# A change to a kernel

A Trainium2 kernel in Tile. Each change is traced through the code before it is run; then its result is given, and at the end why.

## The inputs

From the reference program:

~~~python
D_MODEL = 1024
BATCH = 1
SEQ = 1024
DEPTH = 1
N_MEM = 256
SB_HEADS = 8
SB_HEAD_DIM = 64
SB_WIDTH = SB_HEADS * SB_HEAD_DIM
ML_HEADS = 4
ML_HEAD_DIM = 128
ML_WIDTH = ML_HEADS * ML_HEAD_DIM
ML_CONV = 4
ML_CHUNK = 128
XA_HEADS = 4
XA_HEAD_DIM = 128
XA_WIDTH = XA_HEADS * XA_HEAD_DIM
N_BRANCH = 3
D_FF = 2816
FF_CONV = 3
Q_BLOCK = 128
EPS = 1e-6
IN_SIZES = (SB_WIDTH, SB_WIDTH, SB_WIDTH, ML_WIDTH, ML_WIDTH, ML_WIDTH, ML_WIDTH,
            ML_HEADS, ML_HEADS, XA_WIDTH, N_BRANCH * D_MODEL)
IN_TOTAL = sum(IN_SIZES)
kernel_name = 'stickbreak_mlstm_memxattn_convffn_hybrid'
_drawn_inputs = setup_inputs
def setup_inputs(seed: int = 0) -> dict:
    key = jax.random.key(seed)
    ks = jax.random.split(key, 24)
    def nrm(k, shape, scale):
        return jax.random.normal(k, shape, jnp.float32) * scale
    def gain(k, shape):
        return 1.0 + 0.02 * jax.random.normal(k, shape, jnp.float32)
    return {
        'x': nrm(ks[0], (BATCH, SEQ, D_MODEL), 1.0),
        'mem': nrm(ks[1], (BATCH, N_MEM, D_MODEL), 1.0),
        'g_mix': gain(ks[2], (DEPTH, D_MODEL)),
        'w_in': nrm(ks[3], (DEPTH, D_MODEL, IN_TOTAL), D_MODEL ** -0.5),
        'ml_conv_w': nrm(ks[4], (DEPTH, ML_CONV, 2 * ML_WIDTH), ML_CONV ** -0.5),
        'ml_conv_b': nrm(ks[5], (DEPTH, 2 * ML_WIDTH), 0.01),
        'ml_b_i': nrm(ks[6], (DEPTH, ML_HEADS), 0.1),
        'ml_b_f': jnp.linspace(3.0, 6.0, ML_HEADS, dtype=jnp.float32)[None, :] + nrm(ks[7], (DEPTH, ML_HEADS), 0.1),
        'ml_g_out': gain(ks[8], (DEPTH, ML_HEADS, ML_HEAD_DIM)),
        'g_mem': gain(ks[9], (DEPTH, D_MODEL)),
        'w_mem_kv': nrm(ks[10], (DEPTH, D_MODEL, 2 * XA_WIDTH), D_MODEL ** -0.5),
        'xa_g_q': gain(ks[11], (DEPTH, XA_HEAD_DIM)),
        'xa_g_k': gain(ks[12], (DEPTH, XA_HEAD_DIM)),
        'w_sb_out': nrm(ks[13], (DEPTH, SB_WIDTH, D_MODEL), SB_WIDTH ** -0.5),
        'w_ml_out': nrm(ks[14], (DEPTH, ML_WIDTH, D_MODEL), ML_WIDTH ** -0.5),
        'w_xa_out': nrm(ks[15], (DEPTH, XA_WIDTH, D_MODEL), XA_WIDTH ** -0.5),
        'w_o': nrm(ks[16], (DEPTH, D_MODEL, D_MODEL), D_MODEL ** -0.5),
        'g_ffn': gain(ks[17], (DEPTH, D_MODEL)),
        'w_up': nrm(ks[18], (DEPTH, D_MODEL, 2 * D_FF), D_MODEL ** -0.5),
        'ff_conv_w': nrm(ks[19], (DEPTH, FF_CONV, 2 * D_FF), FF_CONV ** -0.5),
        'ff_conv_b': nrm(ks[20], (DEPTH, 2 * D_FF), 0.01),
        'w_down': nrm(ks[21], (DEPTH, D_FF, D_MODEL), D_FF ** -0.5),
    }
def setup_inputs(seed=0):
    import zlib
    import numpy as np
    out = dict(_drawn_inputs(seed))
    spreads = {}
    factors = {'g_mix': 4.01,
     'ml_conv_b': 64.0,
     'ml_b_i': 200.0,
     'ml_g_out': 96.2,
     'g_mem': 8.0,
     'xa_g_q': 8.0,
     'xa_g_k': 8.0,
     'g_ffn': 13.711,
     'ff_conv_b': 27.327}
    for name, (base, spread) in spreads.items():
        noise = np.random.default_rng([zlib.crc32(name.encode()), seed]).standard_normal(out[name].shape)
        drawn = base * np.exp(spread * noise) if base else spread * noise
        out[name] = __import__('jax').numpy.asarray(drawn.astype(out[name].dtype))
    for name, factor in factors.items():
        out[name] = (out[name] * factor).astype(out[name].dtype)
    return out
~~~

## The kernel

This version passes the check below.

~~~python
import math
from contextlib import ExitStack
import concourse.bass as bass
import concourse.tile as tile
from concourse import mybir
from concourse.masks import make_identity
from concourse._compat import with_exitstack
F32 = mybir.dt.float32
F32R = mybir.dt.float32r
AF = mybir.ActivationFunctionType
ALU = mybir.AluOpType
AX = mybir.AxisListType
PSUM = bass.MemoryType.PSUM
DRAM = bass.MemoryType.DRAM
P = 128
D = 1024
S = 1024
HALF = 512
KT = D // P
NMEM = 256
SBH, SBD = 8, 64
MLH, MLD = 4, 128
XAH, XAD = 4, 128
DFF = 2816
NF = DFF // P
NCH = S // P
EPS = 1e-6
NEG = -1.0
C_GMIX, C_GMEM, C_GFFN, C_CW, C_CB, C_GOUT, C_GQ, C_GK, C_FW, C_FB, C_BI, C_BF, C_END = (
    0, 8, 16, 24, 56, 64, 68, 69, 70, 202, 246, 247, 248)
T_SBQ, T_SBK, T_MLQ, T_MLK, T_MLO, T_XAQ, T_GATE = 0, 4, 8, 12, 16, 20, 24
@with_exitstack
def tile_hybrid_layer(ctx: ExitStack, tc: tile.TileContext, xT, memT, vecs, w_t, w_n, w_kv, w_if,
                      w_br, w_o, w_up, w_dn, outT):
    nc = tc.nc
    const = ctx.enter_context(tc.tile_pool(name="const", bufs=1))
    sb = ctx.enter_context(tc.tile_pool(name="sb", bufs=1))
    ps = ctx.enter_context(tc.tile_pool(name="ps", bufs=2, space=PSUM))
    dr = ctx.enter_context(tc.tile_pool(name="dr", bufs=1, space=DRAM))
    uid = [0]
    def nm(s):
        uid[0] += 1
        return f"{s}_{uid[0]}"
    BUFS = {"h": 16, "pg": 16, "sf": 4, "xk": 1, "xv": 1, "raw": 2, "whi": 2, "wlo": 2, "hf": 8,
            "mw": 8, "sm": 24}
    def T(shape, tag, dt=F32, bufs=None):
        return sb.tile(shape, dt, tag=tag, name=nm(tag), bufs=bufs or BUFS[tag])
    def page(tag="pg", dt=F32):
        return T([P, S], tag, dt)
    def half(dt=F32):
        return T([P, HALF], "hf", dt)
    def small(n, p=P):
        return T([p, n], "sm")
    def bank(tag):
        return ps.tile([P, HALF], F32, tag=tag, name=nm("ps_" + tag), bufs=2)
    def dtile(shape, name):
        return dr.tile(shape, F32, tag=name, name=name)
    def hs(h):
        return slice(h * HALF, (h + 1) * HALF)
    def ts(t):
        return slice(t * P, (t + 1) * P)
    ident = const.tile([P, P], F32, tag="ident", name="ident")
    make_identity(nc, ident)
    ones = const.tile([P, P], F32, tag="ones", name="ones")
    nc.vector.memset(ones, 1.0)
    nhalf = const.tile([P, 8], F32, tag="nhalf", name="nhalf")
    nc.vector.memset(nhalf, -0.5)
    vec = const.tile([P, C_END], F32, tag="vec", name="vec")
    def col(i, n=1):
        return vec[:, i:i + n]
    def split(src, hi, lo, eng=None):
        nc.scalar.activation(hi, src, AF.Copy)
        (eng or nc.vector).tensor_sub(lo, src, hi.bitcast(F32))
    def wsplit(src, tag=None):
        raw = T([P, S], "raw")
        nc.sync.dma_start(raw, src)
        hi = T([P, S], tag or "whi", F32R)
        lo = T([P, S], tag or "wlo", F32R)
        split(raw, hi, lo)
        return hi, lo
    def mm3(out, lh, ll, rh, rl, start, stop):
        nc.tensor.matmul(out, lh, rh, start=start, stop=False)
        nc.tensor.matmul(out, lh, rl, start=False, stop=False)
        nc.tensor.matmul(out, ll, rh, start=False, stop=stop)
    def rstd_cols(ps_cols, n, width):
        c = small(8)[:, :n]
        nc.vector.tensor_scalar(c, ps_cols, 1.0 / width, EPS, op0=ALU.mult, op1=ALU.add)
        r = small(8)[:, :n]
        nc.gpsimd.tensor_tensor(r, c, nhalf[:, :n], op=ALU.pow)
        return r
    def rstd_rows(acc, n):
        nt = n // P
        pc = bank("tr")
        for t in range(nt):
            nc.tensor.matmul(pc[:, t:t + 1], acc[:, ts(t)], ones[:, :1], start=True, stop=True)
        r = rstd_cols(pc[:, :nt], nt, D)
        dg = half()
        for t in range(nt):
            nc.vector.tensor_scalar(dg[:, ts(t)], ident, r[:, t:t + 1], None, op0=ALU.mult)
        pb = bank("tr")
        nc.tensor.matmul(pb[:, :n], ones, dg[:, :n], start=True, stop=True)
        return pb[:, :n]
    def norm_split(src, g, rows, hi, lo):
        n = src.shape[-1]
        t = half()[:, :n]
        nc.vector.scalar_tensor_tensor(t, src, g, rows, op0=ALU.mult, op1=ALU.mult)
        split(t, hi, lo)
    nc.sync.dma_start(vec, vecs)
    mraw = [page() for _ in range(2)]
    for i in range(2):
        nc.sync.dma_start(mraw[i].rearrange("p (k m) -> p k m", k=4),
                          memT[4 * i:4 * i + 4].rearrange("k p m -> p k m"))
    msq = [page() for _ in range(2)]
    for i in range(2):
        nc.scalar.activation(msq[i], mraw[i], AF.Square)
    nc.vector.tensor_add(msq[0], msq[0], msq[1])
    nc.vector.tensor_add(msq[0][:, :512], msq[0][:, :512], msq[0][:, 512:])
    nc.vector.tensor_add(msq[0][:, :256], msq[0][:, :256], msq[0][:, 256:512])
    mrow = rstd_rows(msq[0][:, :NMEM], NMEM)
    mh = [page(dt=F32R) for _ in range(2)]
    ml = [page(dt=F32R) for _ in range(2)]
    for k in range(KT):
        c = slice((k % 4) * NMEM, (k % 4 + 1) * NMEM)
        norm_split(mraw[k // 4][:, c], col(C_GMEM + k), mrow, mh[k // 4][:, c], ml[k // 4][:, c])
    gqk = const.tile([P, 1], F32, tag="gqk", name="gqk")
    nc.vector.tensor_mul(gqk, col(C_GQ), col(C_GK))
    xk = T([P, XAH, NMEM], "xk", bufs=1)
    xv = T([P, 2, XAH * XAD], "xv", bufs=1)
    for which in range(2):
        pm = [bank("pj") for _ in range(2)]
        for b in range(4):
            wh, wl = wsplit(w_kv[which, b])
            for m in range(2):
                for kk in range(2):
                    k = 2 * b + kk
                    c = slice((k % 4) * NMEM + m * P, (k % 4) * NMEM + (m + 1) * P)
                    mm3(pm[m], mh[k // 4][:, c], ml[k // 4][:, c], wh[:, hs(kk)], wl[:, hs(kk)],
                        k == 0, k == KT - 1)
        for m in range(2):
            if which == 1:
                nc.scalar.activation(xv[:, m, :], pm[m], AF.Copy)
                continue
            ss = small(8)
            junk = half()
            for h in range(XAH):
                nc.scalar.activation(junk[:, ts(h)], pm[m][:, ts(h)], AF.Square,
                                     accum_out=ss[:, h:h + 1])
            r = rstd_cols(ss[:, :XAH], XAH, XAD)
            kn = half()
            for h in range(XAH):
                nc.vector.tensor_scalar(kn[:, ts(h)], pm[m][:, ts(h)], r[:, h:h + 1], None, op0=ALU.mult)
            pt = bank("tr")
            for h in range(XAH):
                nc.tensor.transpose(pt[:, ts(h)], kn[:, ts(h)], ident)
            nc.vector.tensor_scalar(xk[:, :, ts(m)], pt.rearrange("p (h m) -> p h m", h=XAH),
                                    gqk, None, op0=ALU.mult)
    hh = [page("h", F32R) for _ in range(KT)]
    hl = [page("h", F32R) for _ in range(KT)]
    for h in (1, 0):
        xr = []
        for i in range(4):
            t = page()
            nc.sync.dma_start(t.rearrange("p (k r) -> p k r", k=2),
                              xT[2 * i:2 * i + 2, :, hs(h)].rearrange("k p r -> p k r"))
            xr.append(t)
        acc = page()
        nc.scalar.activation(acc, xr[0], AF.Square)
        for i in range(1, 4):
            sq = page()
            nc.scalar.activation(sq, xr[i], AF.Square)
            nc.vector.tensor_add(acc, acc, sq)
        nc.vector.tensor_add(acc[:, :HALF], acc[:, :HALF], acc[:, HALF:])
        rows = rstd_rows(acc[:, :HALF], HALF)
        for k in range(KT):
            norm_split(xr[k // 2][:, hs(k % 2)], col(C_GMIX + k), rows, hh[k][:, hs(h)], hl[k][:, hs(h)])
    def proj(src, rh, rl, consume, halves=(1, 0), tag="pj"):
        wh, wl = wsplit(src)
        for h in halves:
            p = bank(tag() if callable(tag) else tag)
            for k in range(KT):
                mm3(p, wh[:, ts(k)], wl[:, ts(k)], rh[k][:, hs(h)], rl[k][:, hs(h)], k == 0, k == KT - 1)
            consume(h, p)
    def proj_in(i, consume):
        proj(w_t[i], hh, hl, consume)
    def proj_nat(which, consume):
        ws = [wsplit(w_n[which, b], "pg") for b in range(4)]
        for t in range(NCH - 1, -1, -1):
            p = bank("pj")
            for k in range(KT):
                wh, wl = ws[k // 2]
                mm3(p, hh[k][:, ts(t)], hl[k][:, ts(t)], wh[:, hs(k % 2)], wl[:, hs(k % 2)],
                    k == 0, k == KT - 1)
            consume(t, p)
    def sb_qk(p):
        qs = [page(dt=F32R) for _ in range(2)]
        ks = [page(dt=F32R) for _ in range(2)]
        kl = page(dt=F32R)
        A, B = slice(0, 64), slice(64, 128)
        def eq(h, b):
            c = hs(h)
            nc.scalar.activation(qs[0][A, c], b[A], AF.Copy)
            nc.scalar.activation(qs[1][B, c], b[B], AF.Copy)
            nc.vector.tensor_sub(qs[0][B, c], b[A], qs[0][A, c].bitcast(F32))
            nc.vector.tensor_sub(qs[1][A, c], b[B], qs[1][B, c].bitcast(F32))
        def ek(h, b):
            c = hs(h)
            nc.scalar.activation(ks[0][A, c], b[A], AF.Copy)
            nc.scalar.activation(ks[1][B, c], b[B], AF.Copy)
            nc.scalar.activation(ks[0][B, c], b[A], AF.Copy)
            nc.scalar.activation(ks[1][A, c], b[B], AF.Copy)
            nc.vector.tensor_sub(kl[A, c], b[A], ks[0][A, c].bitcast(F32))
            nc.vector.tensor_sub(kl[B, c], b[B], ks[1][B, c].bitcast(F32))
        proj_in(T_SBQ + p, eq)
        proj_in(T_SBK + p, ek)
        return qs, ks, kl
    y_d = [dtile([4, P, S], f"y{b}_d") for b in range(3)]
    def store_y(b, j, h, src_ps):
        t = half()
        nc.scalar.activation(t, src_ps, AF.Copy)
        nc.sync.dma_start(y_d[b][j, :, hs(h)], t)
    def sb_attn(p, st):
        qs, ks, kl = st
        pv = None
        for rb in range(NCH - 1, -1, -1):
            n = (NCH - rb) * P
            nb = n // P
            if rb % 4 == 3:
                pv = bank("pv")
            sg, F = [], []
            for a in range(2):
                g, f = page("sf"), page("sf")
                for o in range(0, n, HALF):
                    w = min(HALF, n - o)
                    z = bank("z")
                    c = slice(rb * P + o, rb * P + o + w)
                    nc.tensor.matmul(z[:, :w], qs[a][:, ts(rb)], ks[a][:, c], start=True, stop=False)
                    q = slice(64 * a, 64 * a + 64)
                    nc.tensor.matmul(z[:, :w], qs[a][q, ts(rb)], kl[q, c], start=False, stop=True)
                    nc.scalar.activation(f[:, o:o + w], z[:, :w], AF.Sigmoid, scale=-0.125)
                    nc.scalar.activation(g[:, o:o + w], z[:, :w], AF.Sigmoid, scale=0.125)
                nc.gpsimd.affine_select(out=f[:, :P], in_=f[:, :P], pattern=[[1, P]], compare_op=ALU.is_gt,
                                        fill=1.0, base=0, channel_multiplier=-1)
                nc.gpsimd.affine_select(out=g[:, :P], in_=g[:, :P], pattern=[[1, P]], compare_op=ALU.is_gt,
                                        fill=0.0, base=0, channel_multiplier=-1)
                nc.vector.tensor_tensor_scan(f[:, :n], f[:, :n], f[:, :n], 1.0, op0=ALU.mult, op1=ALU.bypass)
                nc.vector.tensor_mul(g[:, 1:n], g[:, 1:n], f[:, 0:n - 1])
                sg.append(g)
            for o in range(0, nb, 4):
                m = min(4, nb - o)
                wt = []
                for a in range(2):
                    pt = bank("tr")
                    for j in range(m):
                        nc.tensor.transpose(pt[:, ts(j)], sg[a][:, ts(o + j)], ident)
                    t = half()
                    nc.scalar.activation(t[:, :m * P], pt[:, :m * P], AF.Copy)
                    wt.append(t)
                for j in range(m):
                    s = rb + o + j
                    for a in range(2):
                        nc.tensor.matmul(
                            pv[64 * a:64 * a + 64, ts(rb % 4)],
                            sbv[s // 2][:, s % 2, (2 * p + a) * 64:(2 * p + a + 1) * 64],
                            wt[a][:, ts(j)], start=(o + j == 0), stop=(o + j == nb - 1))
            if rb % 4 == 0:
                store_y(0, p, rb // 4, pv)
    st = sb_qk(0)
    sbv = [T([P, 2, HALF], "pg") for _ in range(4)]
    def ev_sbv(t, p):
        nc.scalar.activation(sbv[t // 2][:, t % 2, :], p, AF.Copy)
    proj_nat(0, ev_sbv)
    wraw = T([P, KT, 8], "hf")
    nc.sync.dma_start(wraw, w_if.rearrange("p (k n) -> p k n", n=8))
    wif = T([P, KT, P], "pg", F32R)
    nc.vector.memset(wif.bitcast(F32), 0.0)
    for g in range(2):
        src = wraw[:, :, 4 * g:4 * g + 4]
        hi = wif[:, :, 32 * g:32 * g + 4]
        nc.scalar.activation(hi, src, AF.Copy)
        nc.vector.tensor_sub(wif[:, :, 64 + 32 * g:68 + 32 * g], src, hi.bitcast(F32))
    if_d = dtile([2, MLH, S], "if_d")
    for h in (1, 0):
        p = bank("pj")
        for k in range(KT):
            nc.tensor.matmul(p[:100], wif[:, k, :100], hh[k][:, hs(h)], start=(k == 0), stop=False)
            nc.tensor.matmul(p[:100], wif[:, k, :100], hl[k][:, hs(h)], start=False, stop=(k == KT - 1))
        for g in range(2):
            a, b = half(), half()
            nc.scalar.activation(a[:MLH], p[64 + 32 * g:68 + 32 * g], AF.Copy)
            nc.vector.scalar_tensor_tensor(b[:MLH], p[32 * g:32 * g + 4], vec[:MLH, C_BI + g:C_BI + g + 1],
                                           a[:MLH], op0=ALU.add, op1=ALU.add)
            nc.sync.dma_start(if_d[g, :, hs(h)], b[:MLH])
    R = NCH * MLH
    def rows_tile():
        return T([R, P], "mw")
    gi, gf = rows_tile(), rows_tile()
    for g, t in ((0, gi), (1, gf)):
        nc.sync.dma_start(t, if_d[g].rearrange("h (c t) -> c h t", t=P))
    e = rows_tile()
    nc.scalar.activation(e, gf, AF.Abs)
    nc.scalar.activation(e, e, AF.Exp, scale=-1.0)
    u = rows_tile()
    nc.vector.tensor_scalar(u, e, 1.0, None, op0=ALU.add)
    lu = rows_tile()
    nc.scalar.activation(lu, u, AF.Ln)
    nc.vector.scalar_tensor_tensor(e, u, 1.0, e, op0=ALU.subtract, op1=ALU.subtract)
    nc.vector.reciprocal(u, u)
    nc.vector.tensor_mul(e, e, u)
    nc.vector.tensor_sub(lu, lu, e)
    bcur = rows_tile()
    nc.vector.scalar_tensor_tensor(bcur, gf, 0.0, lu, op0=ALU.min, op1=ALU.subtract)
    def suffix(cur, op):
        s = 1
        while s < P:
            nxt = rows_tile()
            nc.vector.tensor_tensor(nxt[:, :P - s], cur[:, :P - s], cur[:, s:], op=op)
            nc.vector.tensor_copy(nxt[:, P - s:], cur[:, P - s:])
            cur = nxt
            s *= 2
        return cur
    bcum = suffix(bcur, ALU.add)
    ga = T([R, P], "ga", bufs=1)
    nc.vector.tensor_sub(ga, gi, bcum)
    amax = suffix(ga, ALU.max)
    bl_d = dtile([2, R], "bl_d")
    nc.sync.dma_start(bl_d[0].rearrange("(r o) -> r o", o=1), bcum[:, 0:1])
    nc.sync.dma_start(bl_d[1].rearrange("(r o) -> r o", o=1), amax[:, 0:1])
    last = small(16, MLH)
    for g in range(2):
        nc.sync.dma_start(last[:, 8 * g:8 * g + 8].rearrange("h (c o) -> h c o", o=1),
                          bl_d[g].rearrange("(c h o) -> h c o", h=MLH, o=1))
    mp = small(8, MLH)
    nc.vector.memset(mp, 0.0)
    for c in range(NCH - 1, 0, -1):
        nc.vector.tensor_scalar(mp[:, c - 1:c], mp[:, c:c + 1], last[:, 8 + c:9 + c], last[:, c:c + 1],
                                op0=ALU.max, op1=ALU.add)
    mp_d = dtile([NCH, MLH], "mp_d")
    nc.sync.dma_start(mp_d.rearrange("c (h o) -> h c o", o=1), mp.rearrange("h (c o) -> h c o", o=1))
    mprev = small(1, R)
    nc.sync.dma_start(mprev, mp_d.rearrange("c (h o) -> (c h) o", o=1))
    gm = T([R, P], "gm", bufs=1)
    nc.vector.tensor_scalar(gm, amax, mprev, -1.0, op0=ALU.max, op1=ALU.mult)
    ge = rows_tile()
    nc.scalar.activation(ge, gm, AF.Exp, bias=mprev)
    gw = rows_tile()
    nc.scalar.activation(gw, ga, AF.Exp, bias=gm[:, 0:1])
    gfl = rows_tile()
    nc.vector.tensor_sub(gfl, gm, bcum)
    nc.scalar.activation(gfl, gfl, AF.Exp)
    me_d = dtile([2, R, P], "me_d")
    nc.sync.dma_start(me_d[0], gm)
    nc.sync.dma_start(me_d[1], ge)
    pt = bank("tr")
    for i, t in enumerate((ga, gw, gfl)):
        nc.tensor.transpose(pt[:, i * R:(i + 1) * R], t, ident[:R, :R])
    cols = const.tile([P, 3, R], F32, tag="cols", name="cols")
    nc.vector.tensor_copy(cols.rearrange("p a r -> p (a r)"), pt[:, :3 * R])
    for p in range(4):
        sb_attn(p, st)
        if p < 3:
            st = sb_qk(p + 1)
    KAP = (0.5, 0.5 / math.sqrt(MLD))
    cw = const.tile([P, 40], F32, tag="cw", name="cw")
    for g in range(2):
        for a, b, n in ((0, C_CW, 16), (32, C_CB, 4)):
            nc.vector.tensor_scalar(cw[:, a + g * n:a + (g + 1) * n], col(b + g * n, n), KAP[g], None,
                                    op0=ALU.mult)
    def conv(h, p, taps, bias, out, halo):
        n = len(taps)
        nc.scalar.activation(out, p, AF.Identity, bias=bias, scale=taps[0])
        for s in range(1, n):
            nc.vector.scalar_tensor_tensor(out[:, :HALF - s], p[:, s:], taps[s], out[:, :HALF - s],
                                           op0=ALU.mult, op1=ALU.add)
        if h == 1:
            nc.vector.tensor_copy(halo[:, :n - 1], p[:, :n - 1])
        else:
            for s in range(1, n):
                nc.vector.scalar_tensor_tensor(out[:, HALF - s:], halo[:, :s], taps[s], out[:, HALF - s:],
                                               op0=ALU.mult, op1=ALU.add)
    def ml_qk(i):
        out = page()
        g = i // 4
        halo = small(4)
        taps = [cw[:, 4 * i + 3 - s:4 * i + 4 - s] for s in range(4)]
        def ev(h, p):
            y, th = half(), half()
            conv(h, p, taps, cw[:, 32 + i:33 + i], y, halo)
            nc.scalar.activation(th, y, AF.Tanh, scale=0.5 / KAP[g])
            nc.vector.scalar_tensor_tensor(out[:, hs(h)], th, 1.0, y, op0=ALU.add, op1=ALU.mult)
        proj_in(T_MLQ + i, ev)
        return out
    def ml_o(j):
        out = page("sf")
        def ev(h, p):
            c = hs(h)
            nc.scalar.activation(out[:, c], p, AF.Tanh, scale=0.5)
            nc.vector.tensor_scalar(out[:, c], out[:, c], 1.0, 0.5, op0=ALU.add, op1=ALU.mult)
        proj_in(T_MLO + j, ev)
        return out
    def ml_chunk(g, c, q, k, o, state):
        hd = (2 * g, 2 * g + 1)
        me = T([P, 2, 2, P], "hf")
        for i in range(2):
            nc.sync.dma_start(me[:, i].rearrange("p h t -> p (h t)"),
                              me_d[i, 4 * c + 2 * g:4 * c + 2 * g + 2].rearrange("h t -> (h t)")
                              .partition_broadcast(P))
        nc.gpsimd.affine_select(out=me[:, 0], in_=me[:, 0], pattern=[[0, 2], [-1, P]], compare_op=ALU.is_ge,
                                fill=-1e30, base=0, channel_multiplier=1)
        dt_ = T([P, 2, P], "mw")
        qt = T([P, 2, P], "mw")
        for i, h in enumerate(hd):
            r = 4 * c + h
            nc.scalar.activation(dt_[:, i], me[:, 0, i], AF.Exp, bias=cols[:, 0, r:r + 1])
            nc.gpsimd.tensor_mul(qt[:, i], q[i][:, ts(c)], me[:, 1, i])
        pz = bank("z")
        for i in range(2):
            nc.tensor.matmul(pz[:, ts(i)], k[i][:, ts(c)], q[i][:, ts(c)], start=True, stop=True)
        nc.vector.tensor_mul(dt_.rearrange("p h t -> p (h t)"), dt_.rearrange("p h t -> p (h t)"), pz[:, :2 * P])
        vx = vext[c // 2]
        pn = bank("pv")
        first = state[0] is None
        for i, h in enumerate(hd):
            o_ = pn[:, i * 129:(i + 1) * 129]
            if not first:
                nc.tensor.matmul(o_, qt[:, i], state[0][:, i], start=True, stop=False)
            nc.tensor.matmul(o_, dt_[:, i], vx[:, c % 2, h], start=first, stop=True)
        if c > 0:
            kw = T([P, 2, P], "mw")
            pk = bank("tr")
            for i, h in enumerate(hd):
                nc.tensor.transpose(pk[:, ts(i)], k[i][:, ts(c)], ident)
            for i, h in enumerate(hd):
                r = 4 * c + h
                nc.vector.tensor_scalar(kw[:, i], pk[:, ts(i)], cols[:, 1, r:r + 1], None, op0=ALU.mult)
            pst = bank("z")
            for i, h in enumerate(hd):
                nc.tensor.matmul(pst[:, i * 129:(i + 1) * 129], kw[:, i], vx[:, c % 2, h], start=True, stop=True)
            new = T([P, 2, 129], "mst", bufs=2)
            for i in range(2):
                s_ = pst[:, i * 129:(i + 1) * 129]
                if first:
                    nc.vector.tensor_copy(new[:, i], s_)
                else:
                    nc.vector.scalar_tensor_tensor(new[:, i], state[0][:, i], me[:, 1, i, 0:1], s_,
                                                   op0=ALU.mult, op1=ALU.add)
            state[0] = new
        pn2 = pn[:, :258].rearrange("p (h v) -> p h v", h=2)
        rd = small(2)
        r0 = 4 * c + 2 * g
        nc.vector.scalar_tensor_tensor(rd, pn2[:, :, 128], -1.0, cols[:, 2, r0:r0 + 2],
                                       op0=ALU.mult, op1=ALU.max)
        nc.vector.tensor_tensor(rd, rd, pn2[:, :, 128], op=ALU.max)
        nc.vector.reciprocal(rd, rd)
        ss = small(2)
        yn = T([P, 2, P], "mw")
        for i in range(2):
            nc.scalar.activation(yn[:, i], pn2[:, i, :P], AF.Square, scale=rd[:, i:i + 1],
                                 accum_out=ss[:, i:i + 1])
        rr = rstd_cols(ss, 2, MLD)
        for i in range(2):
            nc.vector.tensor_scalar(yn[:, i], pn2[:, i, :P], rd[:, i:i + 1], rr[:, i:i + 1],
                                    op0=ALU.mult, op1=ALU.mult)
        py = bank("tr")
        for i in range(2):
            nc.tensor.transpose(py[:, ts(i)], yn[:, i], ident)
        for i, h in enumerate(hd):
            nc.vector.scalar_tensor_tensor(o[i][:, ts(c)], py[:, ts(i)], col(C_GOUT + h), o[i][:, ts(c)],
                                           op0=ALU.mult, op1=ALU.mult)
    def ml_group_in(g):
        q = [ml_qk(2 * g + i) for i in range(2)]
        k = [ml_qk(4 + 2 * g + i) for i in range(2)]
        return q, k
    def ml_group(g, q, k, o):
        state = [None]
        for c in range(NCH - 1, -1, -1):
            ml_chunk(g, c, q, k, o, state)
        for i in range(2):
            nc.sync.dma_start(y_d[1][2 * g + i], o[i])
    qk = ml_group_in(0)
    vext = [T([P, 2, MLH, 129], "pg") for _ in range(4)]
    for t in vext:
        nc.vector.memset(t[:, :, :, 128:129], 1.0)
    def ev_v(t, p):
        nc.scalar.activation(vext[t // 2][:, t % 2, :, :P], p.rearrange("p (h v) -> p h v", h=MLH), AF.Copy)
    proj_nat(1, ev_v)
    o0 = [ml_o(i) for i in range(2)]
    ml_group(0, *qk, o0)
    qk = ml_group_in(1)
    o1 = [ml_o(2 + i) for i in range(2)]
    def xa_q(h):
        out = page()
        pc = bank("pv")
        def ev(hf, p):
            nc.scalar.activation(out[:, hs(hf)], p, AF.Copy)
            sq = half()
            nc.scalar.activation(sq, p, AF.Square)
            for t in range(4):
                nc.tensor.matmul(pc[:, 4 * hf + t:4 * hf + t + 1], sq[:, ts(t)], ones[:, :1],
                                 start=True, stop=True)
        proj_in(T_XAQ + h, ev)
        r = rstd_cols(pc[:, :8], 8, XAD)
        rs = small(8)
        nc.vector.tensor_scalar(rs, r, 1.0 / math.sqrt(XAD), None, op0=ALU.mult)
        return out, rs
    def xa_attn(h, q, rs):
        for hf in (1, 0):
            pts = [bank("tr") for _ in range(2)]
            for t2 in range(2):
                z = bank("z")
                t0 = 4 * hf + 2 * t2
                for i in range(2):
                    nc.tensor.matmul(z[:, i * NMEM:(i + 1) * NMEM], q[:, ts(t0 + i)], xk[:, h, :],
                                     start=True, stop=True)
                mx, sm = small(2), small(2)
                nc.vector.reduce_max(mx, z.rearrange("p (t m) -> p t m", t=2), axis=AX.X)
                nc.vector.scalar_tensor_tensor(mx, mx, -1.0, rs[:, t0:t0 + 2], op0=ALU.mult, op1=ALU.mult)
                pr = half()
                for i in range(2):
                    c = slice(i * NMEM, (i + 1) * NMEM)
                    nc.scalar.activation(pr[:, c], z[:, c], AF.Exp, bias=mx[:, i:i + 1],
                                         scale=rs[:, t0 + i:t0 + i + 1], accum_out=sm[:, i:i + 1])
                nc.vector.reciprocal(sm, sm)
                for i in range(2):
                    c = slice(i * NMEM, (i + 1) * NMEM)
                    nc.vector.tensor_scalar(pr[:, c], pr[:, c], sm[:, i:i + 1], None, op0=ALU.mult)
                for i in range(2):
                    for m in range(2):
                        nc.tensor.transpose(pts[m][:, ts(2 * t2 + i)],
                                            pr[:, i * NMEM + m * P:i * NMEM + (m + 1) * P], ident)
            pv = bank("pv")
            for m in range(2):
                pT = half()
                nc.scalar.activation(pT, pts[m], AF.Copy)
                nc.tensor.matmul(pv, xv[:, m, ts(h)], pT, start=(m == 0), stop=(m == 1))
            store_y(2, h, hf, pv)
    ml_group(1, *qk, o1)
    for h in range(XAH):
        xa_attn(h, *xa_q(h))
    NG = 12
    gate_d = dtile([NG, P, S], "gate_d")
    def gate(i, store):
        th = {}
        def ev(h, p):
            th[h] = half()
            nc.scalar.activation(th[h], p, AF.Tanh, scale=0.5)
            if store:
                nc.sync.dma_start(gate_d[i, :, hs(h)], th[h])
        proj_in(T_GATE + i, ev)
        return th
    for i in range(NG):
        gate(i, True)
    merged = [page() for _ in range(KT)]
    def get_gate(i):
        if i >= NG:
            return gate(i, False)
        th = {}
        for h in (1, 0):
            th[h] = half()
            nc.sync.dma_start(th[h], gate_d[i, :, hs(h)])
        return th
    ths = {0: get_gate(0)}
    for i in range(3 * KT):
        b, n = i // KT, i % KT
        if i + 1 < 3 * KT:
            ths[i + 1] = get_gate(i + 1)
        if n == 0:
            ys = [wsplit(y_d[b][j], "pg") for j in range(4)]
        if n % 2 == 0:
            wh, wl = wsplit(w_br[b, n // 2])
        th = ths.pop(i)
        for h in (1, 0):
            p = bank("pj")
            for j in range(4):
                c = slice(((n % 2) * 4 + j) * P, ((n % 2) * 4 + j + 1) * P)
                mm3(p, wh[:, c], wl[:, c], ys[j][0][:, hs(h)], ys[j][1][:, hs(h)], j == 0, j == 3)
            dst = merged[n][:, hs(h)]
            if b == 0:
                nc.vector.scalar_tensor_tensor(dst, th[h], 1.0, p, op0=ALU.add, op1=ALU.mult)
            else:
                nc.vector.scalar_tensor_tensor(th[h], th[h], 1.0, p, op0=ALU.add, op1=ALU.mult)
                nc.vector.tensor_add(dst, dst, th[h])
    m_hi = [page("h", F32R) for _ in range(KT)]
    m_lo = [page("h", F32R) for _ in range(KT)]
    for h in (1, 0):
        for n in range(KT):
            split(merged[n][:, hs(h)], m_hi[n][:, hs(h)], m_lo[n][:, hs(h)])
    x1_d = dtile([KT, P, S], "x1_d")
    h2h = [page(dt=F32R) for _ in range(KT)]
    h2l = [page(dt=F32R) for _ in range(KT)]
    for h in (1, 0):
        x1p, x1s = [], []
        acc = half()
        def ev(d):
            def f(h, p):
                xr = half()
                nc.sync.dma_start(xr, xT[d, :, hs(h)])
                if d % 2 == 0:
                    x1p.append(page("sf"))
                x1 = x1p[d // 2][:, hs(d % 2)]
                nc.vector.scalar_tensor_tensor(x1, p, 0.5, xr, op0=ALU.mult, op1=ALU.add)
                nc.sync.dma_start(x1_d[d, :, hs(h)], x1)
                x1s.append(x1)
                if d == 0:
                    nc.scalar.activation(acc, x1, AF.Square)
                else:
                    nc.scalar.activation(xr, x1, AF.Square)
                    nc.vector.tensor_add(acc, acc, xr)
            return f
        for d in range(KT):
            proj(w_o[d], m_hi, m_lo, ev(d), halves=(h,))
        rows = rstd_rows(acc, HALF)
        for k in range(KT):
            norm_split(x1s[k], col(C_GFFN + k), rows, h2h[k][:, hs(h)], h2l[k][:, hs(h)])
    cyc = [0]
    def any_bank():
        cyc[0] += 1
        return ("pj", "z", "tr", "pv")[cyc[0] % 4]
    def ffn_up(f):
        ys = {}
        act = page("h" if f < 16 else ("sf" if f < 20 else ("xk" if f < 21 else "xv")))
        for g in range(2):
            i = g * NF + f
            halo = small(4)
            taps = [col(C_FW + 3 * i + 2 - s) for s in range(3)]
            def ev(h, p):
                y = half()
                conv(h, p, taps, col(C_FB + i), y, halo)
                if g == 0:
                    ys[h] = y
                else:
                    nc.scalar.activation(y, y, AF.Silu)
                    nc.vector.tensor_mul(act[:, hs(h)], y, ys[h])
            proj(w_up[i], h2h, h2l, ev, tag=any_bank)
        return act
    acts = [ffn_up(f) for f in range(NF)]
    for dh in range(2):
        pb = [bank(t) for _ in range(2) for t in ("pj", "z", "tr", "pv")]
        for f2 in range(NF // 2):
            wh, wl = wsplit(w_dn[dh, f2])
            for ff in range(2):
                f = 2 * f2 + ff
                ah, al = page(dt=F32R), page(dt=F32R)
                split(acts[f], ah, al)
                for d in range(4):
                    c = slice(ff * HALF + d * P, ff * HALF + (d + 1) * P)
                    for h in range(2):
                        mm3(pb[2 * d + h], wh[:, c], wl[:, c], ah[:, hs(h)], al[:, hs(h)], f == 0, f == NF - 1)
        for d in range(4):
            for h in range(2):
                dd = 4 * dh + d
                t = half()
                nc.sync.dma_start(t, x1_d[dd, :, hs(h)])
                nc.vector.tensor_add(t, t, pb[2 * d + h])
                nc.sync.dma_start(outT[dd, :, hs(h)], t)
def _lay_out(inp):
    import numpy as np
    f = {k: np.asarray(v) for k, v in inp.items()}
    def tiles(w):
        n = w.shape[1] // P
        return w.reshape(KT, P, n, P).transpose(2, 1, 0, 3).reshape(n, P, KT * P)
    def wide(w):
        return w.reshape(4, 2, P, HALF).transpose(0, 2, 1, 3).reshape(4, P, 2 * HALF)
    def cols(v):
        return v.reshape(-1, P).T
    a = {}
    a["xT"] = f["x"][0][::-1].T.reshape(KT, P, S)
    a["memT"] = f["mem"][0].T.reshape(KT, P, NMEM)
    w = f["w_in"][0]
    o = [0]
    for n in (512, 512, 512, 512, 512, 512, 512, 4, 4, 512, 3072):
        o.append(o[-1] + n)
    sbq, sbk, sbv, mlq, mlk, mlv, mlo, mli, mlf, xaq, gate = (w[:, o[i]:o[i + 1]] for i in range(11))
    a["w_t"] = np.concatenate([tiles(t) for t in (sbq, sbk, mlq, mlk, mlo, xaq, gate)])
    a["w_n"] = np.stack([wide(sbv), wide(mlv)])
    kv = f["w_mem_kv"][0]
    a["w_kv"] = np.stack([wide(kv[:, :512]), wide(kv[:, 512:])])
    a["w_if"] = np.concatenate([mli, mlf], axis=1).reshape(KT, P, 8).transpose(1, 0, 2).reshape(P, KT * 8)
    a["w_br"] = np.stack([
        f[n][0].reshape(4, P, 4, 2, P).transpose(2, 1, 3, 0, 4).reshape(4, P, S)
        for n in ("w_sb_out", "w_ml_out", "w_xa_out")])
    a["w_o"] = tiles(f["w_o"][0])
    a["w_up"] = tiles(f["w_up"][0])
    a["w_dn"] = f["w_down"][0].reshape(NF // 2, 2, P, 2, HALF).transpose(3, 0, 2, 1, 4).reshape(2, NF // 2, P, S)
    z = np.zeros((P, C_END), np.float32)
    z[:, C_GMIX:C_GMIX + 8] = cols(f["g_mix"][0])
    z[:, C_GMEM:C_GMEM + 8] = cols(f["g_mem"][0])
    z[:, C_GFFN:C_GFFN + 8] = cols(f["g_ffn"][0])
    z[:, C_CW:C_CW + 32] = f["ml_conv_w"][0].T.reshape(8, P, 4).transpose(1, 0, 2).reshape(P, 32)
    z[:, C_CB:C_CB + 8] = cols(f["ml_conv_b"][0])
    z[:, C_GOUT:C_GOUT + 4] = f["ml_g_out"][0].T
    z[:, C_GQ] = f["xa_g_q"][0]
    z[:, C_GK] = f["xa_g_k"][0]
    z[:, C_FW:C_FW + 132] = f["ff_conv_w"][0].T.reshape(44, P, 3).transpose(1, 0, 2).reshape(P, 132)
    z[:, C_FB:C_FB + 44] = cols(f["ff_conv_b"][0])
    z[:MLH, C_BI] = f["ml_b_i"][0]
    z[:MLH, C_BF] = f["ml_b_f"][0]
    a["vecs"] = z
    return {k: np.ascontiguousarray(v) for k, v in a.items()}
_ARGS = ("xT", "memT", "vecs", "w_t", "w_n", "w_kv", "w_if", "w_br", "w_o", "w_up", "w_dn")
def kernel(**inputs):
    import numpy as np
    import concourse.bacc as bacc
    from concourse.bass_utils import run_bass_kernel_spmd
    nc = bacc.Bacc("TRN2", target_bir_lowering=False, num_devices=1)
    laid = _lay_out(inputs)
    arrays, args = {}, []
    for name in _ARGS:
        v = laid[name]
        arrays[f"in_{name}_dram"] = v
        args.append(nc.dram_tensor(f"in_{name}_dram", v.shape, mybir.dt.from_np(v.dtype), kind="ExternalInput").ap())
    args.append(nc.dram_tensor("out_0_dram", (KT, P, S), F32, kind="ExternalOutput").ap())
    with tile.TileContext(nc) as tc:
        tile_hybrid_layer(tc, *args)
    r = run_bass_kernel_spmd(nc, [arrays], core_ids=[0])
    o = r.results[0]["out_0_dram"].reshape(D, S)
    return np.ascontiguousarray(o.T[::-1])[None]
~~~

## The check

Each version is built for the chip and then run in the instruction-level simulator with its race detector on. The run must end, and the outputs must be finite and agree with the reference within bounds. A version can fail by a data race, a semaphore race, a deadlock, NaN or inf, wrong values, a read of memory that it has not written, or a refusal by the build. The simulator fills memory that was never written with NaN and refuses most reads of bytes that still belong to an earlier tile. Tile gives a tile its slot at its first write; tiles of one tag take their slots in the order in which the code first writes them, while other ready work may be reordered; a deadlock over slots is found when the kernel is built. The race detector takes semaphore waits and drains, with what follows from them, as order. Queue order serves between TensorE's matmuls and transposes, except in the row-tile case below; on another engine it does not order a compute instruction's write after an earlier compute instruction's read, whatever the distance. It also counts as data races, when nothing orders them, two engines on one PSUM bank and 32-partition quadrant, reads included; two matmuls from different row tiles of one tiling mode into one bank and quadrant; and two Pool instructions in which different Q7 cores both read or both write the same 16 partitions, the cores being counted from each operand's start partition. A wait on an engine's compute instruction covers its earlier compute instructions. Most reads of SBUF or PSUM bytes last written under another tensor's name are refused, padding included.

## Change 1, to the kernel above

~~~diff
--- before.py
+++ after.py
@@ -25,6 +25,7 @@
 NF = DFF // P
 NCH = S // P
 EPS = 1e-6
+NG = 12
 NEG = -1.0
 C_GMIX, C_GMEM, C_GFFN, C_CW, C_CB, C_GOUT, C_GQ, C_GK, C_FW, C_FB, C_BI, C_BF, C_END = (
     0, 8, 16, 24, 56, 64, 68, 69, 70, 202, 246, 247, 248)
@@ -41,14 +42,16 @@
     def nm(s):
         uid[0] += 1
         return f"{s}_{uid[0]}"
-    BUFS = {"h": 16, "pg": 16, "sf": 4, "xk": 1, "xv": 1, "raw": 2, "whi": 2, "wlo": 2, "hf": 8,
-            "mw": 8, "sm": 24}
+    BUFS = {"h": 16, "pg": 16, "sf": 8, "xk": 1, "xv": 1, "raw": 2, "whi": 2, "wlo": 2, "hf": 8,
+            "mw": 8, "sm": 22}
     def T(shape, tag, dt=F32, bufs=None):
         return sb.tile(shape, dt, tag=tag, name=nm(tag), bufs=bufs or BUFS[tag])
     def page(tag="pg", dt=F32):
         return T([P, S], tag, dt)
     def half(dt=F32):
         return T([P, HALF], "hf", dt)
+    def sf(n=HALF):
+        return T([P, n], "sf")
     def small(n, p=P):
         return T([p, n], "sm")
     def bank(tag):
@@ -222,38 +225,42 @@
         qs, ks, kl = st
         pv = None
         for rb in range(NCH - 1, -1, -1):
-            n = (NCH - rb) * P
-            nb = n // P
+            nb = NCH - rb
             if rb % 4 == 3:
                 pv = bank("pv")
-            sg, F = [], []
-            for a in range(2):
-                g, f = page("sf"), page("sf")
-                for o in range(0, n, HALF):
-                    w = min(HALF, n - o)
-                    z = bank("z")
-                    c = slice(rb * P + o, rb * P + o + w)
-                    nc.tensor.matmul(z[:, :w], qs[a][:, ts(rb)], ks[a][:, c], start=True, stop=False)
-                    q = slice(64 * a, 64 * a + 64)
-                    nc.tensor.matmul(z[:, :w], qs[a][q, ts(rb)], kl[q, c], start=False, stop=True)
-                    nc.scalar.activation(f[:, o:o + w], z[:, :w], AF.Sigmoid, scale=-0.125)
-                    nc.scalar.activation(g[:, o:o + w], z[:, :w], AF.Sigmoid, scale=0.125)
-                nc.gpsimd.affine_select(out=f[:, :P], in_=f[:, :P], pattern=[[1, P]], compare_op=ALU.is_gt,
-                                        fill=1.0, base=0, channel_multiplier=-1)
-                nc.gpsimd.affine_select(out=g[:, :P], in_=g[:, :P], pattern=[[1, P]], compare_op=ALU.is_gt,
-                                        fill=0.0, base=0, channel_multiplier=-1)
-                nc.vector.tensor_tensor_scan(f[:, :n], f[:, :n], f[:, :n], 1.0, op0=ALU.mult, op1=ALU.bypass)
-                nc.vector.tensor_mul(g[:, 1:n], g[:, 1:n], f[:, 0:n - 1])
-                sg.append(g)
+            prev = [None, None]
             for o in range(0, nb, 4):
                 m = min(4, nb - o)
+                w = m * P
+                c = slice((rb + o) * P, (rb + o) * P + w)
                 wt = []
                 for a in range(2):
+                    q = slice(64 * a, 64 * a + 64)
+                    g, f = sf(), sf(HALF + 1)
+                    z = bank("z")
+                    nc.tensor.matmul(z[:, :w], qs[a][:, ts(rb)], ks[a][:, c], start=True, stop=False)
+                    nc.tensor.matmul(z[:, :w], qs[a][q, ts(rb)], kl[q, c], start=False, stop=True)
+                    nc.scalar.activation(f[:, 1:w + 1], z[:, :w], AF.Sigmoid, scale=-0.125)
+                    nc.scalar.activation(g[:, :w], z[:, :w], AF.Sigmoid, scale=0.125)
+                    if o == 0:
+                        nc.gpsimd.affine_select(out=f[:, 1:P + 1], in_=f[:, 1:P + 1], pattern=[[1, P]],
+                                                compare_op=ALU.is_gt, fill=1.0, base=0, channel_multiplier=-1)
+                        nc.gpsimd.affine_select(out=g[:, :P], in_=g[:, :P], pattern=[[1, P]],
+                                                compare_op=ALU.is_gt, fill=0.0, base=0, channel_multiplier=-1)
+                        nc.vector.memset(f[:, 0:1], 1.0)
+                        init = 1.0
+                    else:
+                        nc.vector.tensor_copy(f[:, 0:1], prev[a])
+                        init = f[:, 0:1]
+                    nc.vector.tensor_tensor_scan(f[:, 1:w + 1], f[:, 1:w + 1], f[:, 1:w + 1], init,
+                                                 op0=ALU.mult, op1=ALU.bypass)
+                    nc.vector.tensor_mul(g[:, :w], g[:, :w], f[:, 0:w])
+                    prev[a] = f[:, w:w + 1]
                     pt = bank("tr")
                     for j in range(m):
-                        nc.tensor.transpose(pt[:, ts(j)], sg[a][:, ts(o + j)], ident)
+                        nc.tensor.transpose(pt[:, ts(j)], g[:, ts(j)], ident)
                     t = half()
-                    nc.scalar.activation(t[:, :m * P], pt[:, :m * P], AF.Copy)
+                    nc.scalar.activation(t[:, :w], pt[:, :w], AF.Copy)
                     wt.append(t)
                 for j in range(m):
                     s = rb + o + j
@@ -390,11 +397,11 @@
         proj_in(T_MLQ + i, ev)
         return out
     def ml_o(j):
-        out = page("sf")
+        out = {}
         def ev(h, p):
-            c = hs(h)
-            nc.scalar.activation(out[:, c], p, AF.Tanh, scale=0.5)
-            nc.vector.tensor_scalar(out[:, c], out[:, c], 1.0, 0.5, op0=ALU.add, op1=ALU.mult)
+            out[h] = sf()
+            nc.scalar.activation(out[h], p, AF.Tanh, scale=0.5)
+            nc.vector.tensor_scalar(out[h], out[h], 1.0, 0.5, op0=ALU.add, op1=ALU.mult)
         proj_in(T_MLO + j, ev)
         return out
     def ml_chunk(g, c, q, k, o, state):
@@ -464,29 +471,26 @@
         for i in range(2):
             nc.tensor.transpose(py[:, ts(i)], yn[:, i], ident)
         for i, h in enumerate(hd):
-            nc.vector.scalar_tensor_tensor(o[i][:, ts(c)], py[:, ts(i)], col(C_GOUT + h), o[i][:, ts(c)],
-                                           op0=ALU.mult, op1=ALU.mult)
+            oc = o[i][c // 4][:, ts(c % 4)]
+            nc.vector.scalar_tensor_tensor(oc, py[:, ts(i)], col(C_GOUT + h), oc, op0=ALU.mult, op1=ALU.mult)
+            if c % 4 == 0:
+                nc.sync.dma_start(y_d[1][h, :, hs(c // 4)], o[i][c // 4])
     def ml_group_in(g):
         q = [ml_qk(2 * g + i) for i in range(2)]
         k = [ml_qk(4 + 2 * g + i) for i in range(2)]
         return q, k
-    def ml_group(g, q, k, o):
-        state = [None]
-        for c in range(NCH - 1, -1, -1):
-            ml_chunk(g, c, q, k, o, state)
-        for i in range(2):
-            nc.sync.dma_start(y_d[1][2 * g + i], o[i])
-    qk = ml_group_in(0)
+    qk = [ml_group_in(g) for g in range(2)]
     vext = [T([P, 2, MLH, 129], "pg") for _ in range(4)]
     for t in vext:
         nc.vector.memset(t[:, :, :, 128:129], 1.0)
     def ev_v(t, p):
         nc.scalar.activation(vext[t // 2][:, t % 2, :, :P], p.rearrange("p (h v) -> p h v", h=MLH), AF.Copy)
     proj_nat(1, ev_v)
-    o0 = [ml_o(i) for i in range(2)]
-    ml_group(0, *qk, o0)
-    qk = ml_group_in(1)
-    o1 = [ml_o(2 + i) for i in range(2)]
+    og = [ml_o(i) for i in range(4)]
+    state = [[None], [None]]
+    for c in range(NCH - 1, -1, -1):
+        for g in range(2):
+            ml_chunk(g, c, *qk[g], og[2 * g:2 * g + 2], state[g])
     def xa_q(h):
         out = page()
         pc = bank("pv")
@@ -533,36 +537,36 @@
                 nc.scalar.activation(pT, pts[m], AF.Copy)
                 nc.tensor.matmul(pv, xv[:, m, ts(h)], pT, start=(m == 0), stop=(m == 1))
             store_y(2, h, hf, pv)
-    ml_group(1, *qk, o1)
+    qx = [xa_q(h) for h in range(XAH)]
     for h in range(XAH):
-        xa_attn(h, *xa_q(h))
-    NG = 12
-    gate_d = dtile([NG, P, S], "gate_d")
+        xa_attn(h, *qx[h])
+    EARLY = [i for i in range(3 * KT) if i < NG + 2 and i not in (KT, KT + 1)]
+    gate_d = dtile([len(EARLY), P, S], "gate_d")
     def gate(i, store):
         th = {}
         def ev(h, p):
             th[h] = half()
             nc.scalar.activation(th[h], p, AF.Tanh, scale=0.5)
             if store:
-                nc.sync.dma_start(gate_d[i, :, hs(h)], th[h])
+                nc.sync.dma_start(gate_d[EARLY.index(i), :, hs(h)], th[h])
         proj_in(T_GATE + i, ev)
         return th
-    for i in range(NG):
+    for i in EARLY:
         gate(i, True)
     merged = [page() for _ in range(KT)]
     def get_gate(i):
-        if i >= NG:
+        if i not in EARLY:
             return gate(i, False)
         th = {}
         for h in (1, 0):
             th[h] = half()
-            nc.sync.dma_start(th[h], gate_d[i, :, hs(h)])
+            nc.sync.dma_start(th[h], gate_d[EARLY.index(i), :, hs(h)])
         return th
-    ths = {0: get_gate(0)}
+    ths = {i: get_gate(i) for i in range(2)}
     for i in range(3 * KT):
         b, n = i // KT, i % KT
-        if i + 1 < 3 * KT:
-            ths[i + 1] = get_gate(i + 1)
+        if i + 2 < 3 * KT:
+            ths[i + 2] = get_gate(i + 2)
         if n == 0:
             ys = [wsplit(y_d[b][j], "pg") for j in range(4)]
         if n % 2 == 0:
@@ -587,6 +591,10 @@
     x1_d = dtile([KT, P, S], "x1_d")
     h2h = [page(dt=F32R) for _ in range(KT)]
     h2l = [page(dt=F32R) for _ in range(KT)]
+    def h2_norm(h, acc, x1s):
+        rows = rstd_rows(acc, HALF)
+        for k in range(KT):
+            norm_split(x1s[k], col(C_GFFN + k), rows, h2h[k][:, hs(h)], h2l[k][:, hs(h)])
     for h in (1, 0):
         x1p, x1s = [], []
         acc = half()
@@ -594,9 +602,12 @@
             def f(h, p):
                 xr = half()
                 nc.sync.dma_start(xr, xT[d, :, hs(h)])
-                if d % 2 == 0:
-                    x1p.append(page("sf"))
-                x1 = x1p[d // 2][:, hs(d % 2)]
+                if h == 0 and d < 4:
+                    if d % 2 == 0:
+                        x1p.append(page(("xk", "xv")[d // 2]))
+                    x1 = x1p[-1][:, hs(d % 2)]
+                else:
+                    x1 = sf()
                 nc.vector.scalar_tensor_tensor(x1, p, 0.5, xr, op0=ALU.mult, op1=ALU.add)
                 nc.sync.dma_start(x1_d[d, :, hs(h)], x1)
                 x1s.append(x1)
@@ -608,16 +619,21 @@
             return f
         for d in range(KT):
             proj(w_o[d], m_hi, m_lo, ev(d), halves=(h,))
-        rows = rstd_rows(acc, HALF)
-        for k in range(KT):
-            norm_split(x1s[k], col(C_GFFN + k), rows, h2h[k][:, hs(h)], h2l[k][:, hs(h)])
+            if h == 0 and d == 2:
+                h2_norm(1, *kept)
+        kept = (acc, x1s)
+    h2_norm(0, *kept)
     cyc = [0]
     def any_bank():
         cyc[0] += 1
         return ("pj", "z", "tr", "pv")[cyc[0] % 4]
     def ffn_up(f):
         ys = {}
-        act = page("h" if f < 16 else ("sf" if f < 20 else ("xk" if f < 21 else "xv")))
+        if f < 16 or f >= 20:
+            act = page("h" if f < 16 else ("xk" if f < 21 else "xv"))
+            act = [act[:, hs(0)], act[:, hs(1)]]
+        else:
+            act = [sf(), sf()]
         for g in range(2):
             i = g * NF + f
             halo = small(4)
@@ -629,7 +645,7 @@
                     ys[h] = y
                 else:
                     nc.scalar.activation(y, y, AF.Silu)
-                    nc.vector.tensor_mul(act[:, hs(h)], y, ys[h])
+                    nc.vector.tensor_mul(act[h], y, ys[h])
             proj(w_up[i], h2h, h2l, ev, tag=any_bank)
         return act
     acts = [ffn_up(f) for f in range(NF)]
@@ -640,7 +656,8 @@
             for ff in range(2):
                 f = 2 * f2 + ff
                 ah, al = page(dt=F32R), page(dt=F32R)
-                split(acts[f], ah, al)
+                for h in range(2):
+                    split(acts[f][h], ah[:, hs(h)], al[:, hs(h)])
                 for d in range(4):
                     c = slice(ff * HALF + d * P, ff * HALF + (d + 1) * P)
                     for h in range(2):
~~~

### Trace

1. The hunks in order.
 - `NG = 12` becomes a module constant.
 - `BUFS`: `sf` 4 to 8, `sm` 24 to 22. A new `sf(n)` makes a tile of n floats under tag `sf`.
 - `sb_attn`: scan and multiply per 512-column piece, f one column wider, a carry in `prev`; banks `z`, `tr`, `pv`; tags `sf`, `hf`.
 - `ml_o`: a dict of two `sf` halves instead of one page.
 - `ml_chunk` tail: writes `o[i][c // 4]`, stores to `y_d[1]` when `c % 4 == 0`.
 - `ml_group` removed: both groups' q and k are made first, then chunks alternate between groups; tags `pg`, `sf`, `mst`.
 - `xa_q` for all heads before `xa_attn`; tag `pg`, bank `pv`.
 - Gates: an `EARLY` list, and prefetch two ahead; tag `hf`.
 - `h2_norm` delayed for h == 1; x1 in `sf`, `xk`, `xv`.
 - `ffn_up` and the down projection: acts as pairs of halves.

2. Space, in bytes per partition with tiles padded to 32.
 - h 16×4096 = 65536.
 - pg 16×4128 = 66048 (the vext tile is 2·4·129 floats).
 - sf 8×2080 = 16640, since 513 floats are 2052.
 - xk and xv 8192; raw, whi and wlo 24576.
 - hf 16384; mw 8192; sm 22×64 = 1408.
 - ga and gm 1024; mst 2×1056 = 2112; const 2624.
 - The sum is 212736. About 212,800 can be used, so it fits with less than a hundred to spare.

3. `sb_attn` slots, rb = 0. nb = 8, so o = 0 and 4, each with m = 4 and w = 512. Per (o, a) one g and one f: eight `sf` tiles over the row block. Is `prev[a]` still held when the next f is taken? At o = 4, a = 0 the fifth and sixth tiles are written while f(0,0) lives, and eight slots allow it. The next row block's first g reuses g(0,0), whose last reader is the transpose at o = 0. This closes by slot count.

4. Carry values. At o = 0 column 0 of f is 1.0 and the scan fills columns 1 to 512; g[s] times f[s] is the product over earlier keys, and for s = 0 it is times 1.0, as the old `g[:, 1:n]` form left it. At o = 4, `nc.vector.tensor_copy(f[:, 0:1], prev[a])` puts column 512 of the former f in column 0, which also starts the scan. Each column read has been written under f's own name. For rb = 7, w = 128 and the mask covers columns 1 to 128. For rb = 3, nb = 5, the second piece has w = 128 and starts at key 7·128. Values agree.

5. New operands in `sb_attn`. `init = f[:, 0:1]` is a [128,1] pointer scalar in SBUF, starting at partition 0 as the streams do, and Tile places the waits for it. `affine_select` is on SBUF, so Pool does not touch PSUM. Nothing fails here.

6. `ml_o` and the store. Four calls with two halves each take eight `sf` tiles, exactly the eight slots. Their order is h = 1 then 0, and `o[i][c // 4]` indexes h correctly; the store at c = 4 and c = 0 follows the last write of that half. Index arithmetic closes.

7. The `pg` tag around the second `proj_nat`. Sixteen slots. `ml_qk` opens with `out = page()`, which is tag `pg`. The new `qk = [ml_group_in(g) for g in range(2)]` makes 2 groups × (2 q + 2 k) = 8 pages. Then `vext = [T([P, 2, MLH, 129], "pg") for _ in range(4)]`, written by memset: 12. Then `proj_nat(1, ev_v)` runs `ws = [wsplit(w_n[which, b], "pg") for b in range(4)]`, two pages each, 8 more: 20 wanted.
 Before the change the count was 4 + 4 + 8 = 16, which agrees with the constant 16.

8. Can any of the first twelve be released in time? The q and k pages are last read in `ml_chunk`: `ts(c)` slices down to c = 0, in the score matmul, the `tensor_mul` for qt and the transpose of k. Every `ml_chunk` needs `vext[c // 2]`, which `ev_v` fills out of `proj_nat(1)`. The vext pages too are read in the chunks, after `proj_nat(1)`.
 With four slots left, ws[0] and ws[1] take them. ws[2] then needs a slot. ws[0] is read in every trip t = 7 to 0, and the accumulation for t = 7 runs k = 0 to 7 with `ws[k // 2]`, so its k = 4 step waits for ws[2]. Trips t = 6 to 0 come later and also need ws[2] before they end, so ws[0] cannot be released.
 Thus ws[2] waits for a release of ws[0], ws[1], a q/k page or a vext page, and each release waits on an instruction that depends on ws[2]. Could an earlier holder, such as an `sb_qk` page, help? Those are released when `sb_attn` ends and are outside the 20. The cycle stands, on every schedule.

9. The `mst` tag. `new = T([P, 2, 129], "mst", bufs=2)` is untouched, while two states now live at once. c = 7, g = 0 takes slot 0; c = 7, g = 1 takes slot 1. At c = 6, g = 0 the first write of `new` is the `scalar_tensor_tensor` for i = 0, with `state[0][:, 0]` as input. Slot 0 is released only after the i = 1 instruction has read `state[0][:, 1]`, which follows it and writes the same new tile; slot 1 is released only by c = 6, g = 1, later in tag order. That is a second cycle, independent of step 8. Formerly one state alternated between two slots and this did not arise.

10. `xa_q` for all heads: four pages, with `pc` in bank `pv` read by `rstd_cols` before the next head's; two `pv` banks suffice.

11. Gates. `EARLY` is 0 to 13 without 8 and 9, which is 12 entries; gates 8, 9 and 14 onward are computed late. At most three gates live, 6 halves of the 8 `hf` slots, and each store to `gate_d` uses the index that the load uses. Closes.

12. x1. For h = 1, eight `sf` halves; for h = 0, d = 0 to 3 lie in xk and xv, whose earlier readers are the `xa_attn` matmuls. `h2_norm(1, ...)` comes after d = 2, before d = 4 asks for `sf`. `kept` still holds h = 1's pair there. The acts for f = 16 to 19 take 8 halves after `h2_norm(0, ...)` has read x1. Order closes.

13. Weighing. Values, operands and space hold on the printed lines. The two faults are slot cycles: `pg` at the second `proj_nat` (20 pages live, 16 slots) and `mst` in the interleaved chunks. Both are certain; `pg` comes first in the code, and Tile finds such a cycle when the kernel is built. The forecast is a deadlock over slots.

Verdict before the run: it deadlocks (chance of passing: 2 in 100).

### Result

The version deadlocked.

~~~text
DeadlockException: Deadlock detected!
Tile pg_842_4195 (needed by I-4197, InstActivation from kernel.py::75) is waiting for a slot of tag 'pg' of pool 'sb' (bufs=16); all of that tag's slots are held by pg_743_3549, pg_754_3627, pg_765_3705, pg_776_3783, pg_787_3861, pg_798_3939, pg_809_4017, pg_820_4095, pg_831_4173, pg_832_4174, pg_833_4175, pg_834_4176, pg_836_4183, pg_837_4184, pg_839_4189, pg_840_4190.
Tile raw_855_4413 (needed by I-4414, InstDMACopy from kernel.py::79) is waiting for a slot of tag 'raw' of pool 'sb' (bufs=2); all of that tag's slots are held by raw_841_4193, raw_844_4199.
Tile ps_pj_849_4257 (needed by I-4258, InstMatmult from kernel.py::85) is waiting for a slot of tag 'pj' of pool 'ps' (bufs=2); all of that tag's slots are held by ps_pj_847_4205, ps_pj_848_4231.
Tile hf_1018_5129 (needed by I-5130, InstDMACopy from kernel.py::411) is waiting for a slot of tag 'hf' of pool 'sb' (bufs=8); all of that tag's slots are held by hf_1003_5077, hf_898_4711, hf_913_4761, hf_928_4813, hf_943_4865, hf_958_4917, hf_973_4969, hf_988_5023.
If the tiles on a line above must be live at the same time, raise bufs= for their tag or give some of them another tag.
  line 729, in kernel: with tile.TileContext(nc) as tc:
~~~

## Trying a fix

Steps 7 and 8 found it: pg_842 is the 17th page, behind eight q/k, four vext (pg_831 to pg_834) and four ws pages, with bufs=16. The raw, pj and hf lines follow from it. Step 9's mst cycle is mended too, by updating each state in place.

~~~diff
--- before.py
+++ after.py
@@ -443,5 +443,5 @@
             for i, h in enumerate(hd):
                 nc.tensor.matmul(pst[:, i * 129:(i + 1) * 129], kw[:, i], vx[:, c % 2, h], start=True, stop=True)
-            new = T([P, 2, 129], "mst", bufs=2)
+            new = T([P, 2, 129], "mst", bufs=2) if first else state[0]
             for i in range(2):
                 s_ = pst[:, i * 129:(i + 1) * 129]
@@ -480,5 +480,4 @@
         k = [ml_qk(4 + 2 * g + i) for i in range(2)]
         return q, k
-    qk = [ml_group_in(g) for g in range(2)]
     vext = [T([P, 2, MLH, 129], "pg") for _ in range(4)]
     for t in vext:
@@ -487,4 +486,5 @@
         nc.scalar.activation(vext[t // 2][:, t % 2, :, :P], p.rearrange("p (h v) -> p h v", h=MLH), AF.Copy)
     proj_nat(1, ev_v)
+    qk = [ml_group_in(g) for g in range(2)]
     og = [ml_o(i) for i in range(4)]
     state = [[None], [None]]
~~~

Four vext and eight ws pages make 12; the ws pages can be released before all q/k pages are needed, and the chunks then hold 12. Each group keeps one mst tile, so two slots serve and space stays at 212736. The in-place update has equal input and output patterns, and Tile orders it after the matmul that reads the old state. The remaining risk is a second fault in the later x1 or gate hunks, which the trace closes; passing is likely. Chance of passing: 88 in 100.

The patched version passed the check.

The run confirms that the two edits together pass the check, though not on a chip; neither was run alone, so the need for the `mst` edit is not proven by a run. The patch cures the fault and keeps the interleaved chunks. It gives up making q and k before `proj_nat(1, ev_v)`. A third `mst` slot, 1056 bytes, would not fit in the less than a hundred to spare; `pg` has room for the states.

## Why change 1 failed

Tile hands out a tag's slots in the order of first writes, and a slot is free only after its tile's last use; if the last use of every holder depends on the waiting tile, no schedule exists. The message names the holders for `pg`; the code gives the dependences for both tags. Before the change, the second group's q and k came after `ml_group(0, *qk, o0)`, so `proj_nat(1, ev_v)` wanted no more than the 16 `pg` slots, and one state alternated between two `mst` slots.

On a chip. The build stops while the instructions are being ordered, so no program exists and nothing reaches a chip.

The trace in hindsight. Steps 7 and 8 decided it, and their cycle holds. One detail of step 8 is off: the transpose of k stands under `if c > 0:`, so it stops at c = 1; the score matmul and the qt multiply still read the pages at c = 0. Step 3 gives the next row block's first g the slot of g(0,0), but the code writes f before g, so f asks for a slot first; the slot count stands.

Recounted: the 212736-byte sum, 12 `EARLY` entries, 8 `sf` tiles and 6 gate halves.

Step 9's `mst` cycle is not in the message and was not run on its own. The code supports it: two states fill two slots, and the i = 1 instruction both reads the old tile and writes the new one. The patched version lacks it, since `if first else state[0]` updates in place. That version passes, so the doubts closed in the other steps whose lines it keeps are settled for the checker.

To carry over. When a change makes several groups' pages before a step that also takes pages of the same tag, count all pages alive at that step against `bufs`, and ask whether any holder can be released without that step finishing. When interleaved loops share a state tag and each writes its new state to a new tile, count the live states plus the new one.
